# Reordered start-up of the input projection: finer first weight loads and splits, a separate first matmul part, and PE warm-up matmuls

A Trainium2 kernel in raw Bass, reviewed for correctness before it was run.

## The reference

~~~python
import math
import jax, jax.numpy as jnp
from jax import lax
import numpy as np
D_MODEL = 1024
BATCH = 1
SEQ = 512
DEPTH = 1
DEC_BATCH = 8
DEC_SEQ = 4
PAST_LEN = 1024
PAGE_SIZE = 128
D_CONV = D_MODEL // 2
CONV_GROUPS = 8
CONV_W = 3
N_HEADS = 4
HEAD_DK = 64
HEAD_DV = 2 * HEAD_DK
D_ATTN = N_HEADS * HEAD_DV
D_MIX = D_CONV + D_ATTN
D_IN = 3 * D_CONV + 3 * D_ATTN
N_MEM = 256
MEM_HEADS = 4
MEM_DH = D_MODEL // MEM_HEADS
D_FF = 2816
FFN_W = 3
REL_BUCKETS = 32
REL_MAX_EXACT = 16
REL_MAX_DIST = 128
Q_BLOCK = 128
EPS = 1e-6
NEG = -1e30
kernel_name = "hymba_conv_diffattn_decoder_step"
def rmsnorm(x, w):
    xf = x.astype(jnp.float32)
    y = xf * lax.rsqrt(jnp.mean(xf * xf, axis=-1, keepdims=True) + EPS)
    return (y * w.astype(jnp.float32)).astype(x.dtype)
def causal_dwconv(x, prefix, w, b):
    width = w.shape[0]
    t = x.shape[1]
    xp = jnp.concatenate([prefix.astype(x.dtype), x], axis=1)
    y = b
    for j in range(width):
        y = y + w[j] * xp[:, j:j + t]
    return y, xp[:, -(width - 1):]
def t5_bucket(rel):
    n = jnp.maximum(rel, 0)
    nf = jnp.maximum(n, 1).astype(jnp.float32)
    large = REL_MAX_EXACT + (jnp.log(nf / REL_MAX_EXACT) / math.log(REL_MAX_DIST / REL_MAX_EXACT)
                             * (REL_BUCKETS - REL_MAX_EXACT)).astype(jnp.int32)
    large = jnp.minimum(large, REL_BUCKETS - 1)
    return jnp.where(n < REL_MAX_EXACT, n, large)
def diff_attn_core(q, k, v, q_pos, k_pos, rel_bias, lam):
    rel = q_pos[:, None] - k_pos[None, :]
    bias = rel_bias[t5_bucket(rel)].astype(jnp.float32)
    bias = jnp.where((rel >= 0)[..., None], bias, NEG)
    bias = jnp.transpose(bias, (2, 0, 1))[None, :, None]
    s = jnp.einsum('bqhcd,bkhcd->bhcqk', q, k).astype(jnp.float32) * (HEAD_DK ** -0.5) + bias
    p = jax.nn.softmax(s, axis=-1)
    a = p[:, :, 0] - lam * p[:, :, 1]
    return jnp.einsum('bhqk,bkhd->bqhd', a.astype(v.dtype), v)
def diff_attn_prompt(q, k, v, rel_bias, lam):
    b, s = q.shape[0], q.shape[1]
    nb = s // Q_BLOCK
    qb = jnp.transpose(q.reshape(b, nb, Q_BLOCK, N_HEADS, 2, HEAD_DK), (1, 0, 2, 3, 4, 5))
    k_pos = jnp.arange(s)
    def block(args):
        i, q_i = args
        q_pos = i * Q_BLOCK + jnp.arange(Q_BLOCK)
        return diff_attn_core(q_i, k, v, q_pos, k_pos, rel_bias, lam)
    out = lax.map(block, (jnp.arange(nb), qb))
    return jnp.transpose(out, (1, 0, 2, 3, 4)).reshape(b, s, N_HEADS, HEAD_DV)
def split_mix(z):
    o = [0, D_CONV, 2 * D_CONV, 3 * D_CONV, 3 * D_CONV + D_ATTN, 3 * D_CONV + 2 * D_ATTN, D_IN]
    return [z[..., o[i]:o[i + 1]] for i in range(6)]
def head_norm(o, w, lam_init):
    o = rmsnorm(o, w) * (1.0 - lam_init)
    return o.reshape(o.shape[0], o.shape[1], D_ATTN)
def memory_kv(mem, norm_mem_w, w_ckv):
    kv = rmsnorm(mem, norm_mem_w) @ w_ckv
    b, m = mem.shape[0], mem.shape[1]
    return (kv[..., :D_MODEL].reshape(b, m, MEM_HEADS, MEM_DH),
            kv[..., D_MODEL:].reshape(b, m, MEM_HEADS, MEM_DH))
def cross_attn(h, mk, mv, w_cq, w_co):
    b, t = h.shape[0], h.shape[1]
    q = (h @ w_cq).reshape(b, t, MEM_HEADS, MEM_DH)
    s = jnp.einsum('bqhd,bkhd->bhqk', q, mk).astype(jnp.float32) * (MEM_DH ** -0.5)
    p = jax.nn.softmax(s, axis=-1)
    o = jnp.einsum('bhqk,bkhd->bqhd', p.astype(mv.dtype), mv).reshape(b, t, D_MODEL)
    return o @ w_co
def conv_ffn(h, prefix, w_up, conv_w, conv_b, w_down):
    up = h @ w_up
    c, new_state = causal_dwconv(up, prefix, conv_w, conv_b)
    g, u = c[..., :D_FF], c[..., D_FF:]
    return (jax.nn.silu(g) * u) @ w_down, new_state
def setup_inputs(seed: int = 0) -> dict:
    key = jax.random.key(seed)
    ks = jax.random.split(key, 40)
    n_pages = PAST_LEN // PAGE_SIZE
    n_used = DEC_BATCH * n_pages
    n_phys = n_used + n_used // 4
    f32 = jnp.float32
    def nrm(k, shape, scale=1.0):
        return jax.random.normal(k, shape, f32) * scale
    page_table = jax.random.permutation(ks[0], n_phys)[:n_used].reshape(DEC_BATCH, n_pages).astype(jnp.int32)
    return {
        "x_prompt": nrm(ks[1], (BATCH, SEQ, D_MODEL)),
        "x_sample": nrm(ks[2], (DEC_BATCH, DEC_SEQ, D_MODEL)),
        "mem_prompt": nrm(ks[3], (BATCH, N_MEM, D_MODEL)),
        "cache_k": nrm(ks[4], (DEPTH, n_phys, PAGE_SIZE, N_HEADS, 2 * HEAD_DK)),
        "cache_v": nrm(ks[5], (DEPTH, n_phys, PAGE_SIZE, N_HEADS, HEAD_DV)),
        "page_table": page_table,
        "state_conv_mix": nrm(ks[6], (DEPTH, DEC_BATCH, CONV_W - 1, D_CONV)),
        "state_conv_ffn": nrm(ks[7], (DEPTH, DEC_BATCH, FFN_W - 1, 2 * D_FF)),
        "cache_mem_k": nrm(ks[8], (DEPTH, DEC_BATCH, N_MEM, MEM_HEADS, MEM_DH)),
        "cache_mem_v": nrm(ks[9], (DEPTH, DEC_BATCH, N_MEM, MEM_HEADS, MEM_DH)),
        "rel_bias": nrm(ks[10], (REL_BUCKETS, N_HEADS), 0.5),
        "norm_mix_w": 1.0 + nrm(ks[11], (DEPTH, D_MODEL), 0.02),
        "w_in": nrm(ks[12], (DEPTH, D_MODEL, D_IN), D_MODEL ** -0.5),
        "conv_mix_w": nrm(ks[13], (DEPTH, CONV_W, D_CONV), CONV_W ** -0.5),
        "conv_mix_b": nrm(ks[14], (DEPTH, D_CONV), 0.02),
        "lambda_q1": nrm(ks[15], (DEPTH, HEAD_DK), 0.1),
        "lambda_k1": nrm(ks[16], (DEPTH, HEAD_DK), 0.1),
        "lambda_q2": nrm(ks[17], (DEPTH, HEAD_DK), 0.1),
        "lambda_k2": nrm(ks[18], (DEPTH, HEAD_DK), 0.1),
        "subln_w": 1.0 + nrm(ks[19], (DEPTH, HEAD_DV), 0.02),
        "w_out": nrm(ks[20], (DEPTH, D_MIX, D_MODEL), D_MIX ** -0.5),
        "norm_cross_w": 1.0 + nrm(ks[21], (DEPTH, D_MODEL), 0.02),
        "norm_mem_w": 1.0 + nrm(ks[22], (DEPTH, D_MODEL), 0.02),
        "w_cq": nrm(ks[23], (DEPTH, D_MODEL, D_MODEL), D_MODEL ** -0.5),
        "w_ckv": nrm(ks[24], (DEPTH, D_MODEL, 2 * D_MODEL), D_MODEL ** -0.5),
        "w_co": nrm(ks[25], (DEPTH, D_MODEL, D_MODEL), D_MODEL ** -0.5),
        "norm_ffn_w": 1.0 + nrm(ks[26], (DEPTH, D_MODEL), 0.02),
        "w_up": nrm(ks[27], (DEPTH, D_MODEL, 2 * D_FF), D_MODEL ** -0.5),
        "conv_ffn_w": nrm(ks[28], (DEPTH, FFN_W, 2 * D_FF), FFN_W ** -0.5),
        "conv_ffn_b": nrm(ks[29], (DEPTH, 2 * D_FF), 0.02),
        "w_down": nrm(ks[30], (DEPTH, D_FF, D_MODEL), D_FF ** -0.5),
        "norm_final_w": 1.0 + nrm(ks[31], (D_MODEL,), 0.02),
    }
def reference(x_prompt, x_sample, mem_prompt, cache_k, cache_v, page_table, state_conv_mix,
              state_conv_ffn, cache_mem_k, cache_mem_v, rel_bias, norm_mix_w, w_in, conv_mix_w,
              conv_mix_b, lambda_q1, lambda_k1, lambda_q2, lambda_k2, subln_w, w_out,
              norm_cross_w, norm_mem_w, w_cq, w_ckv, w_co, norm_ffn_w, w_up, conv_ffn_w,
              conv_ffn_b, w_down, norm_final_w):
    n_pages = PAST_LEN // PAGE_SIZE
    bp, sp = x_prompt.shape[0], x_prompt.shape[1]
    bs, ts = x_sample.shape[0], x_sample.shape[1]
    xp, xs = x_prompt, x_sample
    kp_l, vp_l, ks_l, vs_l = [], [], [], []
    cmp_l, cms_l, cfp_l, cfs_l, mkp_l, mvp_l = [], [], [], [], [], []
    for l in range(DEPTH):
        lam_init = 0.8 - 0.6 * math.exp(-0.3 * l)
        lam = (jnp.exp(jnp.sum(lambda_q1[l].astype(jnp.float32) * lambda_k1[l].astype(jnp.float32)))
               - jnp.exp(jnp.sum(lambda_q2[l].astype(jnp.float32) * lambda_k2[l].astype(jnp.float32)))
               + lam_init)
        gbp, gcp, up_, qp, kp, vp = split_mix(rmsnorm(xp, norm_mix_w[l]) @ w_in[l])
        gbs, gcs, us, qs, kn, vn = split_mix(rmsnorm(xs, norm_mix_w[l]) @ w_in[l])
        pre_p = gcp * up_
        cp, conv_mix_p = causal_dwconv(pre_p, jnp.zeros((bp, CONV_W - 1, D_CONV), pre_p.dtype),
                                       conv_mix_w[l], conv_mix_b[l])
        yconv_p = gbp * cp
        cs, conv_mix_s = causal_dwconv(gcs * us, state_conv_mix[l], conv_mix_w[l], conv_mix_b[l])
        yconv_s = gbs * cs
        qp5 = qp.reshape(bp, sp, N_HEADS, 2, HEAD_DK)
        kp4 = kp.reshape(bp, sp, N_HEADS, 2 * HEAD_DK)
        vp4 = vp.reshape(bp, sp, N_HEADS, HEAD_DV)
        op = diff_attn_prompt(qp5, kp4.reshape(bp, sp, N_HEADS, 2, HEAD_DK), vp4, rel_bias, lam)
        yattn_p = head_norm(op, subln_w[l], lam_init)
        qs5 = qs.reshape(bs, ts, N_HEADS, 2, HEAD_DK)
        kn4 = kn.reshape(bs, ts, N_HEADS, 2 * HEAD_DK)
        vn4 = vn.reshape(bs, ts, N_HEADS, HEAD_DV)
        k_past = cache_k[l][page_table].reshape(bs, n_pages * PAGE_SIZE, N_HEADS, 2 * HEAD_DK)
        v_past = cache_v[l][page_table].reshape(bs, n_pages * PAGE_SIZE, N_HEADS, HEAD_DV)
        k_all = jnp.concatenate([k_past.astype(kn4.dtype), kn4], axis=1)
        v_all = jnp.concatenate([v_past.astype(vn4.dtype), vn4], axis=1)
        q_pos = PAST_LEN + jnp.arange(ts)
        k_pos = jnp.arange(PAST_LEN + ts)
        os_ = diff_attn_core(qs5, k_all.reshape(bs, PAST_LEN + ts, N_HEADS, 2, HEAD_DK), v_all,
                             q_pos, k_pos, rel_bias, lam)
        yattn_s = head_norm(os_, subln_w[l], lam_init)
        xp = xp + jnp.concatenate([yconv_p, yattn_p], axis=-1) @ w_out[l]
        xs = xs + jnp.concatenate([yconv_s, yattn_s], axis=-1) @ w_out[l]
        mkp, mvp = memory_kv(mem_prompt, norm_mem_w[l], w_ckv[l])
        xp = xp + cross_attn(rmsnorm(xp, norm_cross_w[l]), mkp, mvp, w_cq[l], w_co[l])
        xs = xs + cross_attn(rmsnorm(xs, norm_cross_w[l]), cache_mem_k[l].astype(xs.dtype),
                             cache_mem_v[l].astype(xs.dtype), w_cq[l], w_co[l])
        fp, conv_ffn_p = conv_ffn(rmsnorm(xp, norm_ffn_w[l]),
                                  jnp.zeros((bp, FFN_W - 1, 2 * D_FF), xp.dtype),
                                  w_up[l], conv_ffn_w[l], conv_ffn_b[l], w_down[l])
        fs, conv_ffn_s = conv_ffn(rmsnorm(xs, norm_ffn_w[l]), state_conv_ffn[l],
                                  w_up[l], conv_ffn_w[l], conv_ffn_b[l], w_down[l])
        xp = xp + fp
        xs = xs + fs
        kp_l.append(kp4); vp_l.append(vp4); ks_l.append(kn4); vs_l.append(vn4)
        cmp_l.append(conv_mix_p); cms_l.append(conv_mix_s)
        cfp_l.append(conv_ffn_p); cfs_l.append(conv_ffn_s)
        mkp_l.append(mkp); mvp_l.append(mvp)
    y_prompt = rmsnorm(xp, norm_final_w)
    y_sample = rmsnorm(xs, norm_final_w)
    return (y_prompt, y_sample, jnp.stack(kp_l), jnp.stack(vp_l), jnp.stack(ks_l), jnp.stack(vs_l),
            jnp.stack(cmp_l), jnp.stack(cms_l), jnp.stack(cfp_l), jnp.stack(cfs_l),
            jnp.stack(mkp_l), jnp.stack(mvp_l))
_drawn_inputs = setup_inputs
def setup_inputs(seed=0):
    import zlib
    import numpy as np
    out = dict(_drawn_inputs(seed))
    spreads = {}
    factors = {'conv_mix_b': 5.322,
     'lambda_k1': 2.876,
     'lambda_k2': 4.525,
     'subln_w': 6.432,
     'norm_cross_w': 8.0,
     'norm_mem_w': 2.821,
     'norm_ffn_w': 2.793,
     'conv_ffn_b': 4.885,
     'norm_final_w': 2.901}
    for name, (base, spread) in spreads.items():
        noise = np.random.default_rng([zlib.crc32(name.encode()), seed]).standard_normal(out[name].shape)
        drawn = base * np.exp(spread * noise) if base else spread * noise
        out[name] = __import__('jax').numpy.asarray(drawn.astype(out[name].dtype))
    for name, factor in factors.items():
        out[name] = (out[name] * factor).astype(out[name].dtype)
    return out
~~~

## The kernel before

This version passed the check below.

Parts that the change does not touch are left out, as marked.

~~~python
from contextlib import ExitStack
import numpy as np
import concourse.bass as bass
from concourse import mybir
F32 = mybir.dt.float32
F32R = mybir.dt.float32r
I32 = mybir.dt.int32
ALU = mybir.AluOpType
ACT = mybir.ActivationFunctionType
AX = mybir.AxisListType
P = 128
D_MODEL, SEQ, DEC_BATCH, DEC_SEQ, PAST, PAGE = 1024, 512, 8, 4, 1024, 128
D_CONV, HEADS, DK, DV, N_MEM, D_FF, BUCKETS = 512, 4, 64, 128, 256, 2816, 32
MEM_DH = D_MODEL // HEADS
EPS, NEG = 1e-6, -1e30
LAM_INIT = 0.2
KT = D_MODEL // P
CT = D_CONV // P
FT = D_FF // P
HALF_P, HALF_S = SEQ // 2, DEC_BATCH * DEC_SEQ // 2
HALF = HALF_P + HALF_S
TOK = 2 * HALF
BLOCK = [0, P, HALF + HALF_S, HALF + HALF_S + P]
NPAGES = PAST // PAGE
GROUPS, GB = 2, 4
FFN_GROUPS = [range(0, 8), range(8, 15), range(15, 22)]
DIST = 384
W_RING, W_HI_RING = 4, 3
C_PAGE_RING = 8
VEC_ROWS = 5 * KT + 3 * CT + CT + 1
V_MIX, V_CROSS, V_MEM, V_FFN, V_FINAL = 0, KT, 2 * KT, 3 * KT, 4 * KT
V_CW, V_CB, V_SUB = 5 * KT, 5 * KT + 3 * CT, 5 * KT + 4 * CT
def bucket_onehot():
    import math
    m = np.zeros((BUCKETS + 1, DIST), np.float32)
    for col in range(DIST):
        n = col - (P - 1)
        if n < 0:
# ... lines 39 to 51 left out
OUT_AND_KEYS = [("out", n) for n in range(5)]
OUT_AND_KEYS += [("mem", 0), ("out", 5), ("mem", 1), ("out", 6), ("mem", 2), ("out", 7)]
OUT_AND_KEYS += [("mem", n) for n in range(3, KT)]
FFN_ORDER = []
# ... lines 56 to 64 left out
def make_tiles():
    tiles = []
    def add(phase, kind, i, weight, row0, rows, col):
        tiles.append(dict(phase=phase, kind=kind, i=i, weight=weight, row0=row0, kt=rows // P,
                          col=col, first=all(w["phase"] != phase for w in tiles), n=len(tiles)))
# ... lines 70 to 88 left out
            add("up", kind, i, "w_up", 0, D_MODEL, i * P + (D_FF if kind == "up" else 0))
        else:
            group = FFN_GROUPS[int(phase[4:])]
            add(phase, "add", i, "w_down", group[0] * P, len(group) * P, i * P)
    return tiles
TILES = make_tiles()
TILE = {(t["phase"], t["kind"], t["i"]): t["n"] for t in TILES}
FIRST_BY_HALF, AFTER_IN = TILE["in", "gb", 0], TILE["out", "add", 0]
BY_HALF = range(FIRST_BY_HALF, AFTER_IN)
VALUES = range(TILE["mem", "value", 0], TILE["mem", "value", KT - 1] + 1)
def make_schedule():
    s = []
    def tile(phase, kind, i):
        s.append(("tile", TILE[phase, kind, i]))
    first, second, third = (TILE["in", "q", h] for h in range(3))
    s += [("apply", "in", 0)] + [("first_split", n, 0, 2) for n in (first, second, third)]
    s += [("part", n, 0) for n in (first, second, third)]
    for k in range(1, KT):
        s.append(("apply", "in", k))
        if k <= 3:
            s.append(("first_split", k - 1, 2, KT))
        s += [("part", n, k) for n in (first, second, third)[:3 if k < 4 else 2]]
    s += [("squares", k, "x") for k in range(KT)] + [("first_split", 3, 0, KT), ("norm", "in")]
    s += [("part", third, k) for k in range(4, KT)]
    tile("in", "q", 0)
    tile("in", "q", 1)
    tile("in", "q", 2)
    s += [("setup_2",), ("bias",)]
    tile("in", "q", 3)
    s += [("near",), ("q_blocks",), ("new_bias",)]
    def keys(g, kq):
        return [("k_score", g, kq, h) for h in range(HEADS)]
    beside = [keys(0, kq) for kq in range(4)]
    beside[3] += [("s_soft", 0), ("s_scale", 0)]
    beside.append([("s_turn", 0)])
    beside += [[("v_out", h - 1), ("s_pv", 0, h - 1)] for h in range(1, HEADS + 1)]
    tiles = [("in", kind, h) for kind in ("k", "v") for h in range(HEADS)] + [("in", "gc", 0)]
    for f, steps in zip(tiles, beside, strict=True):
        tile(*f)
        s.extend(steps)
# ... lines 129 to 269 left out
SCHEDULE = make_schedule()
HALVED = {step[1] for step in SCHEDULE if step[0] == "half_tile"}
PARTS = {n: sum(step[:2] == ("part", n) for step in SCHEDULE) for n in range(len(TILES))}
FILLS = {
# ... lines 274 to 280 left out
LAST_CUT = (0, HALF, TOK)
Y_PARTS = [(0, 4), (4, 7), (7, KT)]
# ... lines 283 to 339 left out
NUMBERED = number_fills()
PAGE_GROUPS = [(step[1], "k" if step[0] == "k_score" else "v", step[2]) for step in SCHEDULE
               if (step[0] == "k_score" and step[3] == 0) or step[0] == "s_pv"]
PAGE_AREA = [0, 1, 2, 0, 1, 2, 0, 1] + [0, 1] * 4
PAGE_TURN = [PAGE_AREA[:j].count(area) for j, area in enumerate(PAGE_AREA)]
PAGE_LATER = [next((k for k in range(j + 1, len(PAGE_AREA)) if PAGE_AREA[k] == area), None)
# ... lines 346 to 353 left out
def build(nc, t):
    ctx = ExitStack()
    with ctx:
        sems = {}
        def sem(name):
            if name not in sems:
                sems[name] = ctx.enter_context(nc.semaphore(name))
            return sems[name]
        def sb(name, shape, dtype=F32, stack=ctx, side=None):
            return stack.enter_context(nc.sbuf_tensor(name, shape, dtype, side=side))
# ... lines 364 to 472 left out
        proj = [ctx.enter_context(nc.psum_tensor(f"proj{i}", [P, 2, 512], F32)) for i in range(2)]
        score = ctx.enter_context(nc.psum_tensor("score", [P, 2, 512], F32))
        bank = {"S0": score[:, 0, :], "S1": score[:, 1, :], "Y0": proj[1][:, 0, :], "SB": proj[1][:, 1, :]}
        THIRD = TILE["in", "q", 2]
# ... lines 477 to 479 left out
        for name in ("T0", "T1"):
            bank[name] = ctx.enter_context(nc.psum_tensor(name, [P, 512], F32))[:, :]
# ... lines 482 to 524 left out
        def samples_of(banks):
            return free_dims(banks, HALF_P, [(512 - HALF_P, 2), (DEC_SEQ, GB), (1, DEC_SEQ)])
        def sums_of(u, heads=None):
            area = small[:, 56:64] if u // HEADS % 2 == 0 else small[:, 64:72]
            h = u % HEADS
# ... lines 530 to 532 left out
        def by_half(ap):
            return ap.rearrange("p (a b) -> p a b", a=2)
        def seqs(ap, lo, hi):
            return ap[:, :, lo:hi].rearrange("p (a b) q -> p a b q", a=2)
        def block_cols(ap, k, i):
# ... lines 538 to 546 left out
        IN_LAST, OUT_LAST = TILE["in", "gb", CT - 1], TILE["out", "add", KT - 1]
        MEM_FIRST, CQ_LAST, CO_FIRST = TILE["mem", "mem", 0], TILE["cq", "cq", KT - 1], TILE["co", "add", 0]
        norms = [s[1] for s in SCHEDULE if s[0] == "norm"] + ["final"]
        norm_w = {"in": V_MIX, "mem": V_MEM, "cq": V_CROSS, "up": V_FFN, "final": V_FINAL}
        LATE_NORMS = ["mem"]
# ... lines 552 to 554 left out
        LAST = len(TILES) - 1
        block = ctx.enter_context(nc.Block())
        @block.sync
        def _(sp):
            def load_weights(n):
# ... lines 560 to 564 left out
                if w["kind"] == "value":
                    sp.dma_start(w_raw[:, n % W_RING, :, :], t["w_cv"][w["i"]]).then_inc(w_loaded[n % W_RING], 16)
                    return
                k0 = w["row0"] // P
                sp.dma_start(w_raw[:, n % W_RING, 0:w["kt"], :], t[w["weight"]][w["col"] // P, :, k0:k0 + w["kt"], :]
                             ).then_inc(w_loaded[n % W_RING], 16)
            def load_rows(n, k0, k1, loaded):
                sp.dma_start(w_raw[:, n, k0:k1, :], t["w_in"][TILES[n]["col"] // P, :, k0:k1, :]).then_inc(loaded, 16)
            page_at = {}
            def read_table(g, kq):
# ... lines 575 to 597 left out
            def load_cross(g, cache, kt):
                src = t["cache_mem_k" if cache == "k" else "cache_mem_v"]
                for b in range(GB):
                    n = cross_page(g, cache, kt, b)
                    before = n - C_PAGE_RING
                    if before >= 0:
                        bg, bv, bk = before // 16, before // 8 % 2, before // 4 % 2
                        if not bv:
                            use = use_of["ck_score", bg, bk, 1][0]
                            sp.wait_ge(full[use[0]], use[1] + 1)
                        elif bk == 0:
                            sp.wait_ge(sem("cv_pages_read"), bg + 1)
                        else:
                            use = use_of["cs_pv", bg, 1][1]
                            sp.wait_ge(full[use[0]], use[1] + 1)
                    sp.dma_start(c_pages[:, n % C_PAGE_RING, :], src[4 * g + b, kt, :, :]
                                 ).then_inc(sem(f"page_loaded0_{n % C_PAGE_RING}"), 16)
            sp.dma_start(vec[:, :], t["vec"]).then_inc(sem("vec_loaded"), 16)
            sp.dma_start(x[:, 0, :], t["x"][:, 0, :]).then_inc(sem("x_first_loaded"), 16)
            load_rows(0, 0, 2, sem("w_first_loaded"))
            col = TILES[1]["col"] // P
            sp.dma_start(w_raw[:, 1:3, 0:2, :], t["w_in"][col:col + 2, :, 0:2, :].rearrange("n p k c -> p n k c")
                         ).then_inc(sem("w_next_loaded"), 16)
            sp.dma_start(x[:, 1, :], t["x"][:, 1, :]).then_inc(sem("x_loaded0"), 16)
            load_rows(0, 2, KT, w_loaded[0])
            for j in range(1, 4):
                sp.dma_start(x[:, 2 * j:2 * j + 2, :], t["x"][:, 2 * j:2 * j + 2, :]).then_inc(sem(f"x_loaded{j}"), 16)
                if j == 1:
                    load_rows(1, 2, KT, w_loaded[1])
                    load_rows(2, 2, KT, w_loaded[2])
            load_weights(3)
            sp.wait_ge(sem("ids_loaded"), 16)
            read_table(0, 0)
            load_self(*PAGE_GROUPS[0])
            read_table(0, 1)
            cross_loads = [(g, c, kt) for g in range(GROUPS) for c in ("k", "v") for kt in range(2)]
            for step, uses, latest in NUMBERED:
                kind, arg = step[0], step[1] if len(step) > 1 else None
                if kind == "tile":
                    load_weights(step[1] + 4)
                    if step[1] == THIRD:
                        load_self(*PAGE_GROUPS[1])
                        read_table(0, 2)
                    if step[1] == TILE["cq", "cq", 0]:
                        sp.wait_ge(tile_done, MEM_FIRST + 1)
# ... lines 643 to 668 left out
                if kind == "scale":
                    cols = slice(LAST_CUT[arg], LAST_CUT[arg + 1])
                    for n, (k0, k1) in enumerate(Y_PARTS):
                        sp.wait_ge(sem("y_ready"), 1 + n + len(Y_PARTS) * arg)
                        sp.dma_start(t["out_y"][:, k0:k1, cols], x[:, k0:k1, cols]).then_inc(sem("y_saved"), 16)
        @block.gpsimd
        def _(pool):
            pool.memset(rel[BUCKETS:BUCKETS + 1, :], NEG).then_inc(sem("rel_set"), 1)
            pool.wait_ge(sem("rel_set"), 1)
            pool.memset(norm_area[:, 0:P], 1.0).then_inc(sem("constants_set"), 1)
            pool.memset(eps[:, :], EPS).then_inc(sem("constants_set"), 1)
            pool.memset(q_rows[:, :, :, :], 0.0).then_inc(sem("q_rows_zero"), 1)
            pool.memset(new_bias[:, :, :], NEG).then_inc(sem("new_bias_neg"), 1)
            pool.memset(pre[:, 0:2], 0.0).then_inc(sem("pre_zero"), 1)
            pool.wait_ge(w_loaded[2], 16)
            pool.wait_ge(sem("x_loaded3"), 16)
            pool.dma_start(ident[:, :], t["const_ident"]).then_inc(sem("ident_loaded"), 16)
# ... lines 686 to 795 left out
        def _(pe):
            def values(n):
                part, quarter = divmod(n - VALUES.start, 4)
                pe.wait_ge(w_lo_ready, n + 1)
                if quarter == 0:
                    wait_tile_out(pe, VALUES.start - 2 + part)
                for j in range(2):
                    k, cols = 2 * quarter + j, slice(4 * j, 4 * j + 4)
                    w_h, w_l = w_hi[:, n % W_HI_RING, cols, :], w_lo[:, n % W_RING, cols, :]
                    for a, (act, wt) in enumerate(((a_hi, w_h), (a_lo, w_h), (a_hi, w_l))):
                        for rows in range(2):
                            mm = pe.matmul(proj[part][:, rows, :], act[:, k, rows * P:(rows + 1) * P],
                                           wt.rearrange("p a b -> p (a b)"), start=(k == 0 and a == 0),
                                           stop=(k == KT - 1 and a == 2))
                mm.then_inc(tile_done, 1)
            def tile(n, latest, k0, k1):
                w = TILES[n]
                hi, lo = split[w["phase"]]
                if n <= THIRD and k1 <= 2:
                    pe.wait_ge(sem("w_first_lo"), n + 1)
                else:
                    pe.wait_ge(w_lo_ready, n + 1)
                if n in (AFTER_IN, AFTER_IN + 1):
                    wait_tile_out(pe, AFTER_IN - 1)
                    wait_taken(pe, "SB", latest["SB"])
                elif n == CO_FIRST + 1:
                    wait_taken(pe, "Y0", latest["Y0"])
                    wait_taken(pe, "SB", latest["SB"])
                elif n >= 2 and n != THIRD:
                    wait_tile_out(pe, n - 2)
                width = HALF if w["phase"] != "mem" else N_MEM
                halves = 2 if w["phase"] != "mem" else 1
                for k in range(k0, k1):
                    if w["first"]:
                        if w["phase"] in ready:
                            pe.wait_ge(ready[w["phase"]], k + 1)
                        elif w["phase"] == "out" and k < CT:
                            pe.wait_ge(sem("mixer_ready"), k + 1)
# ... lines 834 to 850 left out
            def unit(n, half):
# ... lines 852 to 864 left out
                mm.then_inc(tile_done if half else half_done, 1)
            def last_half(half, part):
                hi, lo = split["down2"]
                if half == 0 and part == 0:
                    pe.wait_ge(w_lo_ready, LAST + 1)
                    wait_tile_out(pe, LAST - 2)
                kt = TILES[LAST]["kt"]
                cols = slice(LAST_CUT[half], LAST_CUT[half + 1])
                out = proj[LAST % 2][:, half, 0:cols.stop - cols.start]
                for k in range(4) if part == 0 else range(4, kt):
                    w_h, w_l = w_hi[:, LAST % W_HI_RING, k, :], w_lo[:, LAST % W_RING, k, :]
                    pe.matmul(out, w_h, hi[:, k, cols], start=(k == 0), stop=False)
                    pe.matmul(out, w_h, lo[:, k, cols], start=False, stop=False)
                    mm = pe.matmul(out, w_l, hi[:, k, cols], start=False, stop=(k == kt - 1))
                if part:
                    mm.then_inc(tile_done if half else sem("last_half_done"), 1)
            def turn(use, parts):
                wait_empty(pe, use)
                for src, col in parts:
                    rows = src.shape[0]
                    width = int(np.prod(src.shape[1:]))
                    mm = pe.transpose(bank[use[0]][0:width, col:col + rows], src, ident[0:rows, 0:rows])
                mm.then_inc(full[use[0]], 1)
            for step, uses, latest in NUMBERED:
                kind, arg = step[0], step[1] if len(step) > 1 else None
                if kind == "norm":
                    m = norms.index(arg)
                    pe.wait_ge(sem("ones_set"), 1)
                    pe.wait_ge(sem("sums_added"), KT * (m + 1))
                    for half, use in enumerate(uses):
                        wait_empty(pe, use)
                        width = N_MEM if arg == "mem" else HALF
                        out, cols = bank[use[0]][:, 0:width], slice(half * HALF, half * HALF + width)
                        if arg == "in":
                            pe.matmul(out, ones[:, :].bitcast(F32), sums[:, cols], start=True, stop=True).then_inc(full[use[0]], 1)
                            continue
                        pe.wait_ge(sem("sums_split"), m)
                        pe.matmul(out, ones[:, :], split_sums[:, 1, cols], start=True, stop=False)
                        pe.matmul(out, ones[:, :], split_sums[:, 0, cols], start=False, stop=True
                                  ).then_inc(full[use[0]], 1)
                elif kind == "bias":
# ... lines 906 to 909 left out
                    pe.matmul(bank[uses[0][0]][0:HEADS, 0:DIST], rel[0:BUCKETS + 1, :], onehot[0:BUCKETS + 1, :],
                              start=True, stop=True).then_inc(full[uses[0][0]], 1)
                elif kind == "part":
                    tile(arg, latest, step[2], step[2] + 1)
# ... lines 914 to 926 left out
                elif kind == "k_score":
                    g, kq, h = step[1:]
                    out = bank[uses[0][0]]
                    if h == 0:
                        pe.wait_ge(sem("q_rows_ready"), 2 * HEADS)
                        wait_empty(pe, uses[0])
                        if uses[0] == ("S0", 0):
                            wait_tile_out(pe, THIRD)
                        if uses[0] == ("SB", 0):
                            wait_tile_out(pe, FIRST_BY_HALF - 1)
                    for b in range(GB):
                        first = self_page(g, "k", kq, b, 0)
                        if h == 0:
                            wait_page(pe, first)
                            wait_page(pe, first + 1)
                        mm = pe.matmul(out[32 * b:32 * b + 32, 0:2 * P], q_rows[:, h, GB * g + b, :],
                                       free_dims(page(first), h * P, [(HEADS * P, 2), (1, P)]),
# ... lines 944 to 954 left out
                elif kind == "s_turn":
# ... lines 956 to 963 left out
                    pe.matmul(bank[uses[1][0]][0:32, 0:64], s_sb[:, PAST:PAST + 32], fold[:, :],
                              start=True, stop=True).then_inc(full[uses[1][0]], 1)
                elif kind == "s_pv":
                    g, kq = step[1:]
# ... lines 968 to 1107 left out
                elif kind == "final":
# ... lines 1109 to 1113 left out
                    pe.wait_ge(sem("last_squared"), arg + 1)
                    pe.matmul(out, ones[:, :].bitcast(F32), square[:, 1, cols], start=False, stop=True).then_inc(full[uses[0][0]], 1)
        @block.scalar
        def _(act):
# ... lines 1118 to 1120 left out
                chain[0] += 1
                ins.then_inc(sem("act_step"), 1)
                act.wait_ge(sem("act_step"), chain[0])
            def split_hi(n):
                if n >= len(TILES):
                    return
                kt = TILES[n]["kt"]
                act.wait_ge(w_loaded[n % W_RING], 16 * (n // W_RING + 1))
                if n >= W_HI_RING:
                    act.wait_ge(tile_done, n - W_HI_RING + 1)
                act.activation(w_hi[:, n % W_HI_RING, 0:kt, :], w_raw[:, n % W_RING, 0:kt, :],
                               ACT.Copy).then_inc(w_hi_ready, 1)
            def rstd_of(out, in_, width_scale):
                done(act.activation(out, in_, ACT.Ln, bias=eps[0:out.shape[0], 0:1], scale=width_scale))
                return act.activation(out, out, ACT.Exp, scale=-0.5)
            act.dma_start(page_ids[:, :], t["page_table"].rearrange("(o b) n -> o (b n)", o=1)).then_inc(sem("ids_loaded"), 16)
            act.preload_act_table_set("natural_log_exp_and_others")
            act.wait_ge(sem("constants_set"), 1)
            act.activation(ones[:, :], norm_area[:, 0:P], ACT.Copy).then_inc(sem("ones_set"), 1)
            for step, uses, latest in NUMBERED:
                kind, arg = step[0], step[1] if len(step) > 1 else None
                if kind == "setup_2":
                    act.dma_start(mix_prefix[:, :], t["state_conv_mix"]).then_inc(sem("mix_prefix_loaded"), 16)
                    act.dma_start(fvec[:, :], t["fvec"]).then_inc(sem("fvec_loaded"), 16)
                    act.wait_ge(sem("lam_dots"), 2)
                    act.activation(small[:, 42:44], small[:, 40:42], ACT.Exp).then_inc(sem("lam_exp"), 1)
                    act.activation(rstd2, rstd2, ACT.Exp, scale=-1.0).then_inc(sem("rstd2_ready"), 1)
                elif kind == "first_split":
                    k0, k1 = step[2:]
                    part = k1 < KT
                    act.wait_ge(sem("w_next_loaded" if arg else "w_first_loaded") if part else w_loaded[arg], 16)
                    if arg >= W_HI_RING:
                        act.wait_ge(tile_done, arg - W_HI_RING + 1)
                    act.activation(w_hi[:, arg % W_HI_RING, k0:k1, :], w_raw[:, arg, k0:k1, :], ACT.Copy
                                   ).then_inc(sem("w_first_hi") if part else w_hi_ready, 1)
                elif kind == "squares":
                    q = squares[0]
                    squares[0] += 1
                    if q == KT * norms.index("final"):
                        act.preload_act_table_set("natural_log_exp_and_others")
                    if q >= 2:
                        act.wait_ge(sem("sums_added"), q - 1)
                    if q // KT == norms.index("in"):
                        act.wait_ge(sem(f"x_loaded{step[1] // 2}"), 16)
                    elif step[2] == "mem":
                        act.wait_ge(sem("mem_loaded"), 16)
                        wait_full(act, use_of["s_out", 1][0])
                    else:
                        phase = {"cq": "out", "up": "co", "final": "down2"}[norms[q // KT]]
                        wait_tile_out(act, TILE[phase, "add", step[1]])
                    if step[2] == "mem":
                        act.activation(square[:, q % 2, 0:N_MEM], mem_t[:, step[1], :], ACT.Square
                                       ).then_inc(sem("squared"), 1)
                    else:
                        act.activation(square[:, q % 2, :], x[:, step[1], :], ACT.Square
                                       ).then_inc(sem("squared"), 1)
                elif kind == "sum_split":
                    m = norms.index(arg)
                    width = N_MEM if arg == "mem" else TOK
                    act.wait_ge(sem("sums_added"), KT * (m + 1))
                    act.activation(split_sums[:, 1, 0:width], sums[:, 0:width], ACT.Copy).then_inc(sem("sums_hi"), 1)
                elif kind == "norm":
                    act.wait_ge(sem("constants_set"), 2)
                    width = N_MEM if arg == "mem" else HALF
                    log = rstd2 if arg == "in" else rstd
# ... lines 1186 to 1194 left out
                elif kind == "apply":
                    k, w = step[2], vec[:, norm_w[arg] + step[2]:norm_w[arg] + step[2] + 1]
                    if arg == "final":
                        act.activation(x[:, k, :], x[:, k, :], ACT.Copy, scale=w).then_inc(ready["final"], 1)
                    elif arg != "mem":
                        if arg == "cq":
                            act.wait_ge(tile_done, OUT_LAST + 1)
                            wait_tile_out(act, TILE["out", "add", k])
                        if arg == "in":
                            act.wait_ge(sem("vec_loaded"), 16)
                            act.wait_ge(sem(f"x_loaded{k // 2}" if k else "x_first_loaded"), 16)
                        if arg == "up":
                            act.wait_ge(tile_done, CO_FIRST + 1)
# ... lines 1208 to 1235 left out
                elif kind == "mix":
                    act.wait_ge(sem("mix_done"), arg + 1)
                    act.activation(b_hi[:, arg, :], mixed, ACT.Copy).then_inc(sem("mixed_hi"), 1)
                elif kind == "tile":
                    if arg in BY_HALF:
# ... lines 1241 to 1255 left out
                    if w["kind"] == "mem":
                        if w["i"] == 0:
                            act.wait_ge(sem("k_saved"), 16 * HEADS)
                            act.wait_ge(sem("v_saved"), 32)
                            act.wait_ge(sem("mix_saved"), 16)
                        act.activation(mk_t[:, w["i"], :], out[:, 0, 0:N_MEM], ACT.Copy).then_inc(tile_out[arg % 2], 1)
                elif kind == "v_out":
                    wait_full(act, uses[1])
# ... lines 1264 to 1269 left out
                elif kind == "s_norm":
                    wait_full(act, uses[0])
                    src, out = bank[uses[0][0]], o_sbs[1]
                    if arg == 0:
                        act.activation(o_sbs[0], src, ACT.Copy).then_inc(free[uses[0][0]], 1)
                        wait_taken(act, *uses[0])
                        src = o_sbs[0]
# ... lines 1277 to 1292 left out
                elif kind in ("s_out", "p_out"):
# ... lines 1294 to 1298 left out
                    else:
                        act.activation(b_hi[:, 4:8, BLOCK[arg]:BLOCK[arg] + P], quads[uses[0][0]],
                                       ACT.Copy, scale=sub_w[:, 0:1]).then_inc(sem("attn_hi"), 1)
                elif kind == "p_score":
                    i, h = step[1:]
# ... lines 1304 to 1310 left out
                elif kind == "p_turn":
# ... lines 1312 to 1314 left out
                    act.activation(p_keys[:, u % 2, 0:i + 1, :], quads["T0"][:, 0:i + 1, :], ACT.Copy
                                   ).then_inc(free["T0"], 1)
                elif kind == "p_norm":
                    wait_full(act, uses[0])
# ... lines 1319 to 1337 left out
                elif kind == "c_pv":
                    wait_full(act, uses[0])
                    act.activation(prompt(a_hi[:, arg, :]), by_half(bank[uses[0][0]]), ACT.Copy).then_inc(sem("cross_hi"), 1)
                elif kind == "cs_soft":
                    act.wait_ge(sem("cs_max"), arg + 1)
# ... lines 1343 to 1359 left out
                elif kind == "cs_copy":
                    wait_full(act, uses[0])
                    act.activation(o_cross[:, 0:512], bank["S0"], ACT.Copy).then_inc(free["S0"], 1)
                elif kind == "cs_out":
                    for j in range(2):
# ... lines 1365 to 1402 left out
        def _(dve):
# ... lines 1404 to 1414 left out
            def split_lo(n):
                if n >= len(TILES):
                    return
                kt = TILES[n]["kt"]
                dve.wait_ge(w_hi_ready, n + 1)
                dve.tensor_tensor(w_lo[:, n % W_RING, 0:kt, :], w_raw[:, n % W_RING, 0:kt, :],
                                  w_hi[:, n % W_HI_RING, 0:kt, :].bitcast(F32), ALU.subtract).then_inc(w_lo_ready, 1)
            def conv3(pads, outs, cols):
                w = cols[0:3]
                (pp, ps), (op, os) = pads, outs
                side(dve.scalar_tensor_tensor(out=op, in0=by_half(pp[:, 1:1 + SEQ]), scalar=w[1], in1=op,
                                              op0=ALU.mult, op1=ALU.add))
                done(dve.scalar_tensor_tensor(out=os, in0=seqs(ps, 1, 5), scalar=w[1], in1=os,
                                              op0=ALU.mult, op1=ALU.add))
                side(dve.scalar_tensor_tensor(out=op, in0=by_half(pp[:, 2:2 + SEQ]), scalar=w[2], in1=op,
                                              op0=ALU.mult, op1=ALU.add))
                return dve.scalar_tensor_tensor(out=os, in0=seqs(ps, 2, 6), scalar=w[2], in1=os,
                                                op0=ALU.mult, op1=ALU.add)
            for step, uses, latest in NUMBERED:
                kind, arg = step[0], step[1] if len(step) > 1 else None
                if kind == "first_split":
                    k0, k1 = step[2:]
                    part = k1 < KT
                    dve.wait_ge(sem("w_first_hi") if part else w_hi_ready, arg + 1)
                    dve.tensor_tensor(w_lo[:, arg, k0:k1, :], w_raw[:, arg, k0:k1, :],
                                      w_hi[:, arg % W_HI_RING, k0:k1, :].bitcast(F32), ALU.subtract
                                      ).then_inc(sem("w_first_lo") if part else w_lo_ready, 1)
                elif kind == "setup_2":
                    dve.wait_ge(sem("lams_loaded"), 64)
                    for j in range(2):
                        dve.tensor_tensor_reduce(lams[:, 2 * j, :], lams[:, 2 * j, :], lams[:, 2 * j + 1, :], 1.0, 0.0,
                                                 ALU.mult, ALU.add, small[:, 40 + j:41 + j]).then_inc(sem("lam_dots"), 1)
                    dve.wait_ge(sem("lam_exp"), 1)
                    done(dve.tensor_tensor(small[:, 44:45], small[:, 43:44], small[:, 42:43], ALU.subtract))
                    done(dve.tensor_scalar(neg_lam[:, :], small[:, 44:45], -LAM_INIT, None, ALU.add))
                    dve.wait_ge(sem("rows_loaded"), 16)
                    done(dve.tensor_scalar(lam_row[:, :], neg_lam[:, :], -1.0, None, ALU.add))
                    done(dve.tensor_scalar(lam_row[:, :], lam_row[:, :], row_cols[:, 4:5], 1.0, ALU.mult, ALU.add))
                    dve.wait_ge(sem("vec_loaded"), 16)
                    done(dve.tensor_scalar(sub_w[:, :], vec[:, V_SUB:V_SUB + 1], 1.0 - LAM_INIT, None, ALU.mult))
                elif kind == "squares":
                    q = squares[0]
# ... lines 1457 to 1475 left out
                elif kind == "apply" and arg not in ("mem", "final"):
# ... lines 1477 to 1479 left out
                    dve.scalar_tensor_tensor(out=lo[:, k, :], in0=x[:, k, :],
                                             scalar=vec[:, norm_w[arg] + k:norm_w[arg] + k + 1],
                                             in1=hi[:, k, :].bitcast(F32), op0=ALU.mult, op1=ALU.subtract
                                             ).then_inc(ready[arg], 1)
                elif kind == "apply" and arg in LATE_NORMS:
                    m, mem, k = LATE_NORMS.index(arg), arg == "mem", step[2]
                    if k == 0:
# ... lines 1487 to 1490 left out
                        if arg == "cq":
                            dve.wait_ge(tile_done, OUT_LAST + 1)
                    def low(k):
                        dve.wait_ge(sem("normed_hi"), KT * m + k + 1)
                        hi, lo = split[arg]
                        dve.tensor_tensor(lo[:, k, cols], normed[:, k % 3, cols], hi[:, k, cols].bitcast(F32),
                                          ALU.subtract).then_inc(ready[arg], 1)
                    cols = slice(0, N_MEM if mem else TOK)
                    if k >= 3:
                        dve.wait_ge(ready[arg], k - 2)
                    dve.scalar_tensor_tensor(out=normed[:, k % 3, cols], in0=mem_t[:, k, :] if mem else x[:, k, :],
                                             scalar=vec[:, norm_w[arg] + k:norm_w[arg] + k + 1], in1=rstd[:, cols],
# ... lines 1503 to 1609 left out
                elif kind == "v_out":
                    wait_full(dve, uses[0])
                    dve.tensor_copy(v_tok[:, 0:4, arg * P:(arg + 1) * P], quads["T0"]).then_inc(free["T0"], 1)
                elif kind == "k_score":
                    g, kq, h = step[1:]
# ... lines 1615 to 1629 left out
                elif kind == "s_soft":
# ... lines 1631 to 1636 left out
                    for use in use_of["k_score", arg, 3, HEADS - 1]:
                        wait_taken(dve, *use)
                    dve.tensor_reduce(small[:, 0:1], s_sb, AX.X, ALU.max, negate=True).then_inc(sem("s_max"), 1)
                elif kind == "s_scale":
                    dve.wait_ge(sem("s_exp"), arg + 1)
                    done(dve.reciprocal(small[:, 2:3], small[:, 1:2]))
                    done(dve.tensor_tensor(small[:, 3:4], small[:, 2:3], lam_row[:, :], ALU.mult))
                    dve.tensor_scalar(s_sb, s_sb, small[:, 3:4], None, ALU.mult).then_inc(sem("s_prob"), 1)
                elif kind == "s_turn":
                    for use, rows, a0, n in ((uses[0], P, 0, 8 * GB), (uses[1], 32, 8 * GB, GB)):
# ... lines 1647 to 1672 left out
                elif kind == "p_score":
# ... lines 1674 to 1689 left out
                    else:
                        settle()
                        dve.tensor_scalar(bias, most, -1.0, None, ALU.mult).then_inc(sem("p_max"), 1)
                elif kind == "p_scale":
                    dve.wait_ge(sem("p_rstd"), arg + 1)
# ... lines 1695 to 1731 left out
                elif kind == "c_turn":
# ... lines 1733 to 1736 left out
                    dve.tensor_tensor(c_keys_lo[:, keys, cols], quads["T0"], c_keys_hi[:, keys, cols].bitcast(F32),
                                      ALU.subtract).then_inc(free["T0"], 1)
                elif kind == "mv_split":
                    dve.wait_ge(sem("mv_hi"), arg + 1)
# ... lines 1741 to 1751 left out
                elif kind == "cs_soft":
                    wait_taken(dve, *use_of["ck_score", arg, 1, 1][0])
                    dve.tensor_reduce(c_small[:, 16:17], c_s, AX.X, ALU.max, negate=True).then_inc(sem("cs_max"), 1)
                elif kind == "cs_scale":
                    dve.wait_ge(sem("cs_exp"), arg + 1)
                    done(dve.reciprocal(c_small[:, 18:19], c_small[:, 17:18]))
                    dve.tensor_scalar(c_s, c_s, c_small[:, 18:19], None, ALU.mult).then_inc(sem("cs_prob"), 1)
                elif kind == "cs_copy":
                    wait_full(dve, uses[1])
# ... lines 1761 to 1801 left out
                elif kind == "scale":
                    cols = slice(LAST_CUT[arg], LAST_CUT[arg + 1])
                    dve.wait_ge(ready["final"], KT - 1)
                    dve.wait_ge(sem("rstd_ready"), 8 + arg)
                    for k0, k1 in Y_PARTS:
# ... lines 1807 to 1814 left out
_OUTS = [("y", (P, KT, TOK)), ("k", (P, HEADS, TOK)), ("v_prompt", (1, 1, SEQ, HEADS, DV)),
# ... lines 1816 to 1855 left out
def kernel(**inputs):
# ... lines 1857 to 1864 left out
    for name, a in given.items():
        arrays[f"in_{name}"] = a
        t[name] = nc.dram_tensor(f"in_{name}", a.shape, mybir.dt.from_np(a.dtype), kind="ExternalInput").ap()
    for name, shape in _OUTS:
        t[f"out_{name}"] = nc.dram_tensor(f"out_{name}", shape, F32, kind="ExternalOutput").ap()
    t["scratch_bias"] = nc.dram_tensor("scratch_bias", (HEADS, DIST), F32, kind="Internal").ap()
# ... lines 1871 to 1874 left out
~~~

## The change

The change shortens the time before the first projection matmul and keeps the PE array busy while the first loads arrive. The first three weight tiles now come in as rows 0:2, 2:4 and 4:8, each split into high and low parts as it lands. The first slice of x is loaded from the ACT queue. Tile 0 starts on its high parts before the low parts exist, and seven throwaway matmuls on a constant area run first. The copy that makes `ones` moves from the head of the ACT stream to just before the first squares.

~~~diff
--- before.py
+++ after.py
@@ -12,8 +12,9 @@
 D_MODEL, SEQ, DEC_BATCH, DEC_SEQ, PAST, PAGE = 1024, 512, 8, 4, 1024, 128
 D_CONV, HEADS, DK, DV, N_MEM, D_FF, BUCKETS = 512, 4, 64, 128, 256, 2816, 32
 MEM_DH = D_MODEL // HEADS
 EPS, NEG = 1e-6, -1e30
+WARM = 7
 LAM_INIT = 0.2
 KT = D_MODEL // P
 CT = D_CONV // P
 FT = D_FF // P
@@ -100,14 +101,19 @@
     s = []
     def tile(phase, kind, i):
         s.append(("tile", TILE[phase, kind, i]))
     first, second, third = (TILE["in", "q", h] for h in range(3))
-    s += [("apply", "in", 0)] + [("first_split", n, 0, 2) for n in (first, second, third)]
+    s += [("first_split", first, 0, 2), ("apply", "in", 0)]
+    s += [("first_split", n, 0, 2) for n in (second, third)]
     s += [("part", n, 0) for n in (first, second, third)]
     for k in range(1, KT):
         s.append(("apply", "in", k))
-        if k <= 3:
-            s.append(("first_split", k - 1, 2, KT))
+        if k == 1:
+            s += [("first_split", n, 2, 4) for n in (first, second, third)]
+        if k in (2, 3):
+            s.append(("first_split", k - 2, 4, KT))
+        if k == 5:
+            s.append(("first_split", third, 4, KT))
         s += [("part", n, k) for n in (first, second, third)[:3 if k < 4 else 2]]
     s += [("squares", k, "x") for k in range(KT)] + [("first_split", 3, 0, KT), ("norm", "in")]
     s += [("part", third, k) for k in range(4, KT)]
     tile("in", "q", 0)
@@ -611,21 +617,21 @@
                             use = use_of["cs_pv", bg, 1][1]
                             sp.wait_ge(full[use[0]], use[1] + 1)
                     sp.dma_start(c_pages[:, n % C_PAGE_RING, :], src[4 * g + b, kt, :, :]
                                  ).then_inc(sem(f"page_loaded0_{n % C_PAGE_RING}"), 16)
+            load_rows(0, 0, 2, sem("w_first_loaded"))
             sp.dma_start(vec[:, :], t["vec"]).then_inc(sem("vec_loaded"), 16)
-            sp.dma_start(x[:, 0, :], t["x"][:, 0, :]).then_inc(sem("x_first_loaded"), 16)
-            load_rows(0, 0, 2, sem("w_first_loaded"))
-            col = TILES[1]["col"] // P
-            sp.dma_start(w_raw[:, 1:3, 0:2, :], t["w_in"][col:col + 2, :, 0:2, :].rearrange("n p k c -> p n k c")
+            col = TILES[0]["col"] // P
+            sp.dma_start(w_raw[:, 1:3, 0:2, :], t["w_in"][col + 1:col + 3, :, 0:2, :].rearrange("n p k c -> p n k c")
                          ).then_inc(sem("w_next_loaded"), 16)
             sp.dma_start(x[:, 1, :], t["x"][:, 1, :]).then_inc(sem("x_loaded0"), 16)
-            load_rows(0, 2, KT, w_loaded[0])
+            sp.dma_start(w_raw[:, 0:3, 2:4, :], t["w_in"][col:col + 3, :, 2:4, :].rearrange("n p k c -> p n k c")
+                         ).then_inc(sem("w_third_loaded"), 16)
             for j in range(1, 4):
                 sp.dma_start(x[:, 2 * j:2 * j + 2, :], t["x"][:, 2 * j:2 * j + 2, :]).then_inc(sem(f"x_loaded{j}"), 16)
-                if j == 1:
-                    load_rows(1, 2, KT, w_loaded[1])
-                    load_rows(2, 2, KT, w_loaded[2])
+                if j < 3:
+                    load_rows(j - 1, 4, KT, w_loaded[j - 1])
+            load_rows(2, 4, KT, w_loaded[2])
             load_weights(3)
             sp.wait_ge(sem("ids_loaded"), 16)
             read_table(0, 0)
             load_self(*PAGE_GROUPS[0])
@@ -810,10 +816,20 @@
                 mm.then_inc(tile_done, 1)
             def tile(n, latest, k0, k1):
                 w = TILES[n]
                 hi, lo = split[w["phase"]]
-                if n <= THIRD and k1 <= 2:
-                    pe.wait_ge(sem("w_first_lo"), n + 1)
+                if n == 0 and k0 == 0:
+                    pe.wait_ge(sem("w_first_hi"), 1)
+                    pe.wait_ge(sem("in_hi"), 1)
+                    for wt, act, low in ((w_hi, hi, None), (w_lo, hi, sem("w_first_lo")), (w_hi, lo, ready["in"])):
+                        if low is not None:
+                            pe.wait_ge(low, 1)
+                        for half in range(2):
+                            pe.matmul(proj[0][:, half, 0:HALF], wt[:, 0, 0, :], act[:, 0, half * HALF:(half + 1) * HALF],
+                                      start=(low is None), stop=False)
+                    return
+                if n <= THIRD and k1 <= 4:
+                    pe.wait_ge(sem("w_first_lo"), n + 1 if k1 <= 2 else THIRD + 2 + n)
                 else:
                     pe.wait_ge(w_lo_ready, n + 1)
                 if n in (AFTER_IN, AFTER_IN + 1):
                     wait_tile_out(pe, AFTER_IN - 1)
@@ -884,8 +900,11 @@
                     rows = src.shape[0]
                     width = int(np.prod(src.shape[1:]))
                     mm = pe.transpose(bank[use[0]][0:width, col:col + rows], src, ident[0:rows, 0:rows])
                 mm.then_inc(full[use[0]], 1)
+            pe.wait_ge(sem("constants_set"), 1)
+            for _ in range(WARM):
+                pe.matmul(bank["T0"][:, 0:P], norm_area[:, 0:P], norm_area[:, 0:P], start=True, stop=True)
             for step, uses, latest in NUMBERED:
                 kind, arg = step[0], step[1] if len(step) > 1 else None
                 if kind == "norm":
                     m = norms.index(arg)
@@ -1132,12 +1151,11 @@
                                ACT.Copy).then_inc(w_hi_ready, 1)
             def rstd_of(out, in_, width_scale):
                 done(act.activation(out, in_, ACT.Ln, bias=eps[0:out.shape[0], 0:1], scale=width_scale))
                 return act.activation(out, out, ACT.Exp, scale=-0.5)
+            act.dma_start(x[:, 0, :], t["x"][:, 0, :]).then_inc(sem("x_first_loaded"), 16)
             act.dma_start(page_ids[:, :], t["page_table"].rearrange("(o b) n -> o (b n)", o=1)).then_inc(sem("ids_loaded"), 16)
             act.preload_act_table_set("natural_log_exp_and_others")
-            act.wait_ge(sem("constants_set"), 1)
-            act.activation(ones[:, :], norm_area[:, 0:P], ACT.Copy).then_inc(sem("ones_set"), 1)
             for step, uses, latest in NUMBERED:
                 kind, arg = step[0], step[1] if len(step) > 1 else None
                 if kind == "setup_2":
                     act.dma_start(mix_prefix[:, :], t["state_conv_mix"]).then_inc(sem("mix_prefix_loaded"), 16)
@@ -1147,16 +1165,22 @@
                     act.activation(rstd2, rstd2, ACT.Exp, scale=-1.0).then_inc(sem("rstd2_ready"), 1)
                 elif kind == "first_split":
                     k0, k1 = step[2:]
                     part = k1 < KT
-                    act.wait_ge(sem("w_next_loaded" if arg else "w_first_loaded") if part else w_loaded[arg], 16)
+                    if k0 == 0:
+                        act.wait_ge(sem("w_next_loaded" if arg else "w_first_loaded"), 16)
+                    else:
+                        act.wait_ge(sem("w_third_loaded") if part else w_loaded[arg], 16)
                     if arg >= W_HI_RING:
                         act.wait_ge(tile_done, arg - W_HI_RING + 1)
                     act.activation(w_hi[:, arg % W_HI_RING, k0:k1, :], w_raw[:, arg, k0:k1, :], ACT.Copy
                                    ).then_inc(sem("w_first_hi") if part else w_hi_ready, 1)
                 elif kind == "squares":
                     q = squares[0]
                     squares[0] += 1
+                    if q == 0:
+                        act.wait_ge(sem("constants_set"), 1)
+                        act.activation(ones[:, :], norm_area[:, 0:P], ACT.Copy).then_inc(sem("ones_set"), 1)
                     if q == KT * norms.index("final"):
                         act.preload_act_table_set("natural_log_exp_and_others")
                     if q >= 2:
                         act.wait_ge(sem("sums_added"), q - 1)
@@ -1434,9 +1458,9 @@
                 kind, arg = step[0], step[1] if len(step) > 1 else None
                 if kind == "first_split":
                     k0, k1 = step[2:]
                     part = k1 < KT
-                    dve.wait_ge(sem("w_first_hi") if part else w_hi_ready, arg + 1)
+                    dve.wait_ge(sem("w_first_hi") if part else w_hi_ready, THIRD + 2 + arg if part and k0 else arg + 1)
                     dve.tensor_tensor(w_lo[:, arg, k0:k1, :], w_raw[:, arg, k0:k1, :],
                                       w_hi[:, arg % W_HI_RING, k0:k1, :].bitcast(F32), ALU.subtract
                                       ).then_inc(sem("w_first_lo") if part else w_lo_ready, 1)
                 elif kind == "setup_2":
~~~

## The check

The check is the build for the chip, then a run in the instruction-level simulator with its race detector on. The run must end, and the outputs must be finite and agree with the reference within bounds. The ways it can end:

A. it passes
B. a data race: two accesses to the same memory (SBUF, PSUM or DRAM) that nothing orders, a PSUM bank conflict among them
C. a semaphore race: a wait that different increments can meet, or an increment or clear that is not ordered with a wait and can change what the wait sees
D. deadlock or hang: instructions wait on each other for ever, whether the build finds the cycle, the simulator stops, or the run times out
E. NaN or inf turns up in an output or on the way
F. wrong values: finite, but they differ from the reference by more than the check allows
G. a read of memory that was never written or still holds another tile's data, or an access out of bounds
H. the build refuses the kernel: no space, an operand or instruction that the hardware rules do not allow, or a check of the builder such as low-precision accumulation
I. the chip stops the program with an error

## The review, before the run

**Least trusted place: ACT's choice of load semaphore in `first_split`.** The old line chose by `part`: an early semaphore for a partial split, otherwise `w_loaded[arg]`. The new code tests `if k0 == 0:` first and then waits for `w_next_loaded` or `w_first_loaded`. The schedule has ten such steps:

- (0,0,2) waits for `w_first_loaded`; (1,0,2) and (2,0,2) wait for `w_next_loaded`. These are right.
- (0..2,2,4) have `part` true and `k0` nonzero, so they wait for `w_third_loaded`. These are right.
- (0..2,4,8) wait for `w_loaded[arg]`. These are right.
- `("first_split", 3, 0, KT)` has k0 = 0 and k1 = 8. It now waits for `w_next_loaded` >= 16, the load of rows 0:2 of tiles 1 and 2, which was met long before.

Tile 3 is loaded by `load_weights(3)`, which increments `w_loaded[3]`. No wait for `w_loaded[3]` >= 16 remains in the shown code. The next use of that semaphore is `split_hi(7)`, at 32.

ACT then reads `w_raw[:, 3, 0:8, :]`. DVE, ordered only behind ACT by `w_hi_ready` >= 4, reads it again for the subtraction.

Other orderings that might cover this read:

- `tile_done` >= 1 says PE finished tile 0, which uses no part of tile 3.
- `w_loaded[2]` and `x_loaded3` belong to DMAs issued before `load_weights(3)` on the same queue. The Trainium skill's page "DMA: Bandwidth & Descriptors" says an order of issue gives no order of completion; only the full semaphore count does.
- `sums_added` comes from the squares chain and depends on x.

So the DMA write and the ACT and DVE reads are unordered. By time, the bytes have probably landed. After `w_loaded[2]`, ACT still runs one split, two applies and eight squares of 544 columns, about 7 µs, against roughly 1.5 µs of transfer for 512 KiB. NaN or wrong values are therefore less likely than a race report.

**Partial split counts.** `w_first_hi` and `w_first_lo` are incremented in the order tiles 0,1,2 (rows 0:2), then 0,1,2 (rows 2:4), giving 1 to 6. DVE waits for `arg + 1`, or `THIRD + 2 + arg` = 4, 5, 6. PE waits for `n + 1` when k1 <= 2, else 4 + n. All match. Rows 4:8 increment `w_hi_ready` and `w_lo_ready` to 1, 2, 3, and tile 3 makes 4.

**Deadlock.** The 2:4 splits stand at k = 1 and the 4:8 splits at k = 2, 3 and 5. Each precedes the parts that need it; the third tile's k >= 4 parts follow the squares. No cycle was found. `in_hi` is incremented in lines not shown; a wrong name would hang.

**Tile 0, part 0.** Each half of `proj[0]` is its own bank. `start` is true only on the w_hi × hi pass, so the w_lo × hi and w_hi × lo passes accumulate. Their waits are `w_first_lo` >= 1 and `ready["in"]` >= 1. This is the same sum in another order.

**Warm-up.** PE waits for `constants_set` >= 1, set after the `norm_area` memset. It writes T0, and only PE writes T0 until a later use raises `full`. Nothing reads the warm-up result, and later T0 matmuls start afresh in PE order.

**`ones`.** ACT writes it before its first square, and PE's norm waits for `ones_set`. Safe.

**x slice 0.** It is loaded from ACT's queue, and apply 0 waits for `x_first_loaded`. Later ACT reads follow in program order.

**Shapes.** The new rows 2:4 load uses the same "n p k c -> p n k c" form as the old rows 0:2 load, with three tiles. `col + 1:col + 3` names the tiles that `TILES[1]` named before, given that the three q tiles lie side by side. Space and dtypes are unchanged.

Chances: A 6, B 83, C 3, D 3, E 2, F 1, G 2, H 0, I 0.

Forecast: B.

## The result

The version failed with a data race.

~~~text
RaceCondition: Single-core race (core 0)
READ(w_raw) without proper synchronization with prior op WRITE(w_raw) that updates w_loaded3 to 16, but this READ only waited on w_loaded3 >= 0. The prior op is SDMA packets on HWDGE queue of SP (qSPDynamicHW) engines 0,1,2,3,4,5,6,7,8,9,10,11,12,13,14,15 (#11 on engine 0).
Prior Instruction I-63 :  SP DMACopy out=[dt.float32@w_raw_set+3072:[[4096, 128], [1, 1024]]] in=[dt.float32@in_w_in_set+1966080:[[1024, 128], [1, 1024]]] queue=qSPDynamicHW mode=Copy oob_is_err=True cce_op=AluOpType.bypass single_packet=False ant_dge_precooked=True  update:S[w_loaded3]+=16
Current Instruction I-9203 : ACT Activation wait:S[tile_done]>=1 out=[dt.float32r@w_hi_set:[[3072, 128], [1, 1024]]] in=[dt.float32@w_raw_set+3072:[[4096, 128], [1, 1024]], 0, 1, 0] func=ActivationFunctionType.Copy  update:S[w_hi_ready]++1
~~~

## The repair

A later version passed the same check. Against the failing version:

~~~diff
--- before.py
+++ after.py
@@ -1160,19 +1160,19 @@
                 if kind == "setup_2":
                     act.dma_start(mix_prefix[:, :], t["state_conv_mix"]).then_inc(sem("mix_prefix_loaded"), 16)
                     act.dma_start(fvec[:, :], t["fvec"]).then_inc(sem("fvec_loaded"), 16)
                     act.wait_ge(sem("lam_dots"), 2)
                     act.activation(small[:, 42:44], small[:, 40:42], ACT.Exp).then_inc(sem("lam_exp"), 1)
                     act.activation(rstd2, rstd2, ACT.Exp, scale=-1.0).then_inc(sem("rstd2_ready"), 1)
                 elif kind == "first_split":
                     k0, k1 = step[2:]
                     part = k1 < KT
-                    if k0 == 0:
+                    if part and k0 == 0:
                         act.wait_ge(sem("w_next_loaded" if arg else "w_first_loaded"), 16)
                     else:
                         act.wait_ge(sem("w_third_loaded") if part else w_loaded[arg], 16)
                     if arg >= W_HI_RING:
                         act.wait_ge(tile_done, arg - W_HI_RING + 1)
                     act.activation(w_hi[:, arg % W_HI_RING, k0:k1, :], w_raw[:, arg, k0:k1, :], ACT.Copy
                                    ).then_inc(sem("w_first_hi") if part else w_hi_ready, 1)
                 elif kind == "squares":
                     q = squares[0]
~~~

## Why

**The fault.** In the `first_split` branch of the ACT stream, the old code picked its load semaphore by `part = k1 < KT`. A partial split waited for an early semaphore, and a full one waited for `w_loaded[arg]`. The failing version tests `if k0 == 0:` first and waits there for `sem("w_next_loaded" if arg else "w_first_loaded")`.

Nine of the ten `first_split` steps still find the right semaphore. The tenth is `("first_split", 3, 0, KT)`. It starts at row 0 but covers all eight rows, so `part` is false. It now takes the early branch and waits for `w_next_loaded` at 16, which reports rows 0:2 of tiles 1 and 2. Tile 3 is brought in by `load_weights(3)`, which increments `w_loaded[3]`.

**The message, line by line.**

- The DMA writes `w_raw_set+3072`. One ring slot holds 8 × 128 = 1024 elements per partition, so this is slot 3.
- Its source offset is 1966080 = 15 × 131072, with 131072 = 128 × 1024 elements per column tile. The q columns begin at 3 × 512 / 128 = 12, so column tile 15 is the q tile of head 3, which is tile 3.
- The ACT instruction reads `w_raw_set+3072` and writes `w_hi_set` at offset 0, which is slot 3 % 3 = 0.
- It carries `S[tile_done]>=1`, from `act.wait_ge(tile_done, arg - W_HI_RING + 1)` with 3 - 3 + 1 = 1. That wait protects the reuse of `w_hi` slot 0. It says nothing about the load.
- "only waited on w_loaded3 >= 0" means that no wait for that semaphore stood before the read.

So SP issues the DMA, ACT passes a wait that was met by other loads, and nothing orders the landing of tile 3 before the read.

**The repair.** The only changed line is `if part and k0 == 0:`. For tile 3, `part` is false, so the step goes to the `else` branch, and `sem("w_third_loaded") if part else w_loaded[arg]` gives `w_loaded[3]` at 16. The other nine steps keep the branch they had. This is a cure: the reader waits for the full count of the DMA that writes the bytes it reads.

DVE reads the same slot in its subtraction. It waits for `w_hi_ready` at `arg + 1` = 4, which the tile 3 split on ACT raises after the three splits of rows 4:8. The repaired wait therefore covers the DVE read too.

**What has nothing to do with it.** The later version passed with the rest of the change untouched. As far as this check goes, that clears the warm-up matmuls, the separate first part of tile 0, the regrouped loads, the x slice moved to the ACT queue, the moved `ones` copy and the new `THIRD + 2 + arg` counts.

**Not settled.** The run stopped at this first report. It does not show whether the bytes had landed when ACT read them, nor whether the DVE read would have been reported next.

## On a chip

Yes, it can do harm on a chip: if ACT reached the split before tile 3's load had landed, `w_hi` would be made from old bytes and head 3's queries could come out wrong with no error. This rests on the code and on the Trainium skill's page "DMA: Bandwidth & Descriptors", which says that only the full semaphore increment shows that the data has landed. How often the load would lose that race was not run; the squares and applies ahead of the split give it some time.

## The review in hindsight

The review named the cause and the letter. The deciding step was to list all ten `first_split` steps and evaluate the new branch for each, which exposed `("first_split", 3, 0, KT)` as the one step with k0 = 0 and a full range. It then closed the ways out: `tile_done` >= 1 concerns tile 0, and the semaphores of earlier DMAs on the same queue do not stand for a later one. It also saw that DVE is ordered only behind ACT.

One small flaw lies in the timing aside. "roughly 1.5 µs of transfer" counts the bytes alone and leaves out the fixed cost of about 2 µs per DMA that the skill page gives, and any loads queued ahead. Bytes and fixed cost together, about 3.5 µs, stay below the review's 7 µs of ACT work; the loads queued ahead were not estimated. The review used the aside to rate NaN or wrong values below a race report.

## What to carry to other kernels

When a condition that selects a semaphore is rewritten, list every step that reaches it, the ones the change did not mean to touch included, and evaluate the new test for each. For each read of a loaded buffer, name the DMA that wrote those bytes and find the wait for that DMA's own full count. A wait already met by an earlier load, or one that guards the reuse of a different buffer, does not by itself order the read, and an order of issue on one queue does not replace a wait for that full count.
